# Transformer encoder layer: attention, pooling heads, feed-forward, gated output

A Trainium2 kernel in Tile, and a series of changes to it. Each change is traced through the code, then its result is given.

The kernel projects twelve 128-token tiles, runs pooled heads and softmax attention, then a feed-forward over three 512-token chunks and a gated output stage. Most matrix products split their float32 operands into high and low parts, and PE, ACT, DVE and Pool follow program order, with semaphores derived from tile accesses. Nearly all large tiles share the 49 slots of one tag, while chunk activations and operands are parked in DRAM tiles such as `h_d`, `mo_d` and `w_d`. Background work is written as generators in the first-in first-out queue `chores`, advanced by `step()`; attention output pieces wait in `fill`. The feed-forward uses seven products per pair of blocks, fed by `feeding`, and scales `hT[c]` by its mean square before and by the reciprocal after.

## The inputs

The reference program's inputs, by name, type and shape:

~~~text
x_prompt: float32 [1, 512, 1024]
x_sample: float32 [1, 1024, 1024]
p_prompt: float32 [1, 1, 512, 256]
p_sample: float32 [1, 1, 1024, 256]
norm_mix_g: float32 [1, 1024]
w_in: float32 [1, 1024, 1280]
q_norm_g: float32 [1, 64]
k_norm_g: float32 [1, 64]
w_pool: float32 [1, 4, 128, 128]
pool_scale: float32 [1, 512]
w_out: float32 [1, 1024, 1024]
norm_mlp_g: float32 [1, 1024]
w_up: float32 [1, 1024, 4096]
w_down: float32 [1, 4096, 1024]
norm_ple_g: float32 [1, 1024]
w_ple_gate: float32 [1, 1024, 1024]
w_ple_proj: float32 [1, 256, 1024]
final_norm_g: float32 [1024]
~~~

## The kernel

This version passes the check below. Parts that the changes do not touch are left out, as marked.

~~~python
import math
from collections import deque
from contextlib import ExitStack
import concourse.bass as bass
import concourse.tile as tile
from concourse import mybir
from concourse._compat import with_exitstack
F32 = mybir.dt.float32
F32R = mybir.dt.float32r
AF = mybir.ActivationFunctionType
ALU = mybir.AluOpType
AX = mybir.AxisListType
PSUM = bass.MemoryType.PSUM
DRAM = bass.MemoryType.DRAM
NOSYNC = mybir.DependencyInfo(mybir.DependencyClass.NoSync, mybir.DependencyReason.DATA)
P = 128
D = 1024
KD = D // P
EPS = 1e-6
NQ, NKV, HD = 8, 2, 64
NH = NQ + NKV
WINDOWS = (2, 4, 8, 16)
PAD = 8
SEQS = ((0, 4), (4, 8))
NT = 12
NF = 32
CH = 512
SLOT = 2 * (CH + 2 * PAD)
NSLOT = 49
@with_exitstack
def encoder_layer(ctx, tc, xT, xn, xr, pT, w1, w2, w_pool, w_out, w_up, w_down, w_gate, w_proj,
# ... lines 32 to 37 left out
        def matmul(*a, **k):
            last_pe[0] = nc.tensor.matmul(*a, **k).ins
        @staticmethod
        def transpose(*a, **k):
            last_pe[0] = nc.tensor.transpose(*a, **k).ins
    def load(dst, src):
        ins = sy.dma_start(dst, src).ins
        if last_pe[0] is not None:
            tc.add_manual_dep(ins, last_pe[0].name, NOSYNC, reason="not before its turn")
    def as32(ap):
        return ap.bitcast(F32)
    def flat(ap):
        return as32(ap).rearrange("p a b -> p (a b)" if len(ap.shape) == 3 else "p a b c -> p (a b c)")
    const = ctx.enter_context(tc.tile_pool(name="const", bufs=1))
    small = ctx.enter_context(tc.tile_pool(name="small", bufs=4))
    slots = ctx.enter_context(tc.tile_pool(name="slots", bufs=NSLOT))
    dram = ctx.enter_context(tc.tile_pool(name="dram", bufs=1, space=DRAM))
    pst = ctx.enter_context(tc.tile_pool(name="pst", bufs=2, space=PSUM))
    eng = mybir.EngineType
    ctx.enter_context(tc.manual_schedule(engines={eng.PE, eng.Activation, eng.DVE, eng.Pool}))
    def slot(shape, dt, name):
        n = math.prod(shape[1:])
        full = slots.tile([P, SLOT], dt, tag="s", name=name)
        v = full[:, 0:n]
        if len(shape) == 3:
            v = v.rearrange("p (a b) -> p a b", a=shape[1])
        elif len(shape) == 4:
            v = v.rearrange("p (a b c) -> p a b c", a=shape[1], b=shape[2])
        return v
    def tp_ps(name):
        return pst.tile([P, CH], F32, tag="tp", name=name)
    def psum_tags(side="left", **tags):
        pool = tc.alloc_tile_pool(name="ps_" + "_".join(tags), bufs=1, space=PSUM, side=side, reuse_waits="tile")
        def get(tag, name):
            return pool.tile([P, tags[tag][0] * CH], F32, tag=tag, name=name, bufs=tags[tag][1])
        return get, pool.release
    mhalf = const.tile([P, NH], F32, name="mhalf")
    gp.memset(mhalf, -0.5)
    def rstd_of(ss, eps, name, n=1):
        r = small.tile([P, NH], F32, tag="rstd", name=name, bufs=6)
        gp.tensor_scalar(r[:, :n], ss[:, :n], eps, None, op0=ALU.add)
        gp.tensor_tensor(r[:, :n], r[:, :n], mhalf[:, :n], op=ALU.pow)
        return r
    def three(a, b):
        return ((a[0], b[0]), (a[0], b[1]), (a[1], b[0]))
    qs_d = [dram.tile([P, NQ * P], F32, name=f"qs_d{t}") for t in range(NT)]
    yT_d = [[dram.tile([P, D], F32, name=f"yT_d{c}_{g}") for g in range(4)] for c in range(3)]
    ps, ps_free = psum_tags(z=(3, 2))
    xt, W1, W2 = {}, {}, {}
    def load_x(t, parts=(slice(0, KD),)):
        raw = slot([P, KD, P], F32, f"xt{t}")
        for part in parts:
            load(raw[:, part], xT[t][:, part])
        return raw
    def split_x(t, raw, part=slice(0, KD)):
        if part.start == 0:
            xt[t] = [slot([P, KD, P], F32R, f"x{t}_{i}") for i in range(2)]
        hi, lo = (x[:, part] for x in xt[t])
        sc.copy(hi, raw[:, part])
        ve.tensor_tensor(lo, raw[:, part], as32(hi), op=ALU.subtract)
    def load_xn(t):
        nat = slot([P, D], F32, f"xn{t}")
        load(nat, xn[t * P:(t + 1) * P, :])
        return nat
    def stat_x(t, nat):
        ss = small.tile([P, 1], F32, tag="ss", name=f"ssx{t}")
        sc.activation(nat, nat, AF.Square, scale=1.0 / math.sqrt(D), accum_out=ss)
        rx[t] = rstd_of(ss, EPS, f"rx{t}")
    rx = {}
    w2raw = {}
    gmix_sb = const.tile([P, KD], F32, name="gmix_sb")
# ... lines 109 to 119 left out
    def split_w(k, raws):
        g = gmix_sb[:, k:k + 1]
        parts = [(raws[0], W1[k]), (raws[1], W2[k])]
        if k == 0:
            parts[:1] = [(raws[0][:, h], [w[:, h] for w in W1[k]]) for h in (slice(0, CH), slice(CH, D))]
        for r, W in parts:
            sc.activation(W[0], r, AF.Copy, scale=g)
            ve.scalar_tensor_tensor(W[1], r, g, as32(W[0]), op0=ALU.mult, op1=ALU.subtract)
# ... lines 128 to 156 left out
    id_sb = const.tile([P, P], F32, name="id_sb")
    load(id_sb, ident)
    gple_sb = const.tile([P, KD], F32, name="gple_sb")
    load(gple_sb, g_ple)
    gmlp_sb = const.tile([P, KD], F32, name="gmlp_sb")
    load(gmlp_sb, g_mlp)
    gfin_sb = const.tile([P, KD], F32, name="gfin_sb")
    load(gfin_sb, g_fin)
    ones_sb = const.tile([P, P], F32R, name="ones_sb")
    gp.memset(as32(ones_sb), 1.0)
    gp.tensor_scalar(ones_sb, as32(ones_sb), 1.0, 1.0, op0=ALU.mult, op1=ALU.mult)
    psc_sb = const.tile([P, 4], F32, name="psc_sb")
    load(psc_sb, p_scale)
    edge_sb = const.tile([P, 4, 2 * PAD], F32, name="edge_sb")
# ... lines 171 to 174 left out
    for nm, g in (("q", q_g), ("k", k_g)):
        graw = small.tile([P, HD], F32, tag="graw", name=f"g{nm}", bufs=2)
# ... lines 177 to 186 left out
    def transpose4(dst, src):
        for i in range(4):
            pe.transpose(dst[:, i * P:(i + 1) * P], src[:, i * P:(i + 1) * P], id_sb)
    zs = {}
    def mm_k(t, k):
        if k == 0:
            zs[t] = ps("z", f"z{t}")
        z = zs[t]
        hi = [(i, j, 0) for j in range(3) for i in range(2)] if k == 0 and t < 2 else [(i, j, 0) for i in range(2) for j in range(3)]
        lo = [(0, j, 1) for j in range(3)]
        for i, j, w_ in (hi[:3] + lo + hi[3:] if k else hi + lo):
            w = W2[k][w_] if j == 2 else W1[k][w_][:, j * CH:(j + 1) * CH]
            pe.matmul(z[:, j * CH:min((j + 1) * CH, 1280)], xt[t][i][:, k, :], w,
                      start=k == 0 and i + w_ == 0, stop=k == KD - 1 and i == 1)
    ks, vs, uT = {}, {}, {}
    def start_chunk(c):
        ks[c] = [slot([P, NKV, CH], F32R, f"ks{c}_{i}") for i in range(2)]
        vs[c] = slot([P, 4, NKV, P], F32R, f"vs{c}")
    def start_u(c):
        two = [slot([P, 2, CH + 2 * PAD], F32, f"uT{c}{i}") for i in range(2)]
        uT[c] = two
        for i in range(2):
            if c != 2:
                gp.memset(two[i][:, :, 0:PAD], 0.0)
            if c != 1:
                gp.memset(two[i][:, :, PAD + CH:], 0.0)
    ev = {}
    def evac(t, s):
# ... lines 215 to 232 left out
        hs = small.tile([P, NH], F32, tag="hs", name=f"hs{t}", bufs=2)
# ... lines 234 to 236 left out
    def rotary(t):
        for _ in rotary_steps(t):
            pass
# ... lines 240 to 252 left out
        def dup(ap):
            return ap.unsqueeze(2).to_broadcast([P, NKV, 2, 32])
# ... lines 255 to 322 left out
    def pool_step():
        while windows:
            try:
                return next(windows[0])
            except StopIteration:
                windows.popleft()
                return
    def pool_product(c, g, dhl):
        py = tp_ps(f"py{c}{g}")
        for i, (w_, d_) in enumerate(three([w[:, g, :] for w in wp], [dhl[:, 0], dhl[:, 1]])):
            pe.matmul(py, w_, d_, start=i == 0, stop=i == 2)
        y = slot([P, 2, CH], F32R, f"y{c}{g}")
        sc.activation(y[:, 0], py, AF.Copy, scale=psc_sb[:, g:g + 1])
        ve.scalar_tensor_tensor(y[:, 1], py, psc_sb[:, g:g + 1], as32(y[:, 0]), op0=ALU.mult, op1=ALU.subtract)
        sy.dma_start(yT_d[c][g], flat(y))
    qsb = {}
    def load_q(t):
        qsb[t] = slot([P, NQ, P], F32R, f"qb{t}")
        load(as32(qsb[t]).rearrange("p h t -> p (h t)"), qs_d[t])
    fill = deque()
    WO = {}
    hT = {}
    def load_wo(k):
        WO[k] = slot([P, D], F32, f"wor{k}")
        load(WO[k], w_out[k * P:(k + 1) * P, :])
    def split_wo(k, e):
        raw, WO[k] = WO[k], [slot([P, D], F32R, f"wo{k}_{i}") for i in range(2)]
        sc.copy(WO[k][0], raw)
        e.tensor_tensor(WO[k][1], raw, as32(WO[k][0]), op=ALU.subtract)
    class Unit:
        def __init__(self, s, t, g):
            self.s, self.t, self.g = s, t, g
            self.t0, self.n = SEQS[s]
            self.nc = self.n // 4
            self.id = f"{t}_{g}"
            self.sums = small.tile([P, 4, 2], F32, tag="sums", name=f"sums{self.id}", bufs=3)
            self.pr, self.S = {}, {}
            self.o = None
            self.pt = {}
        def score(self, j, tag="s"):
            hq, nch = self.g * 4 + j, self.nc
            S = ps(tag, f"S{self.id}{j}") if tag == "s" else tp_ps(f"S{self.id}{j}")
# ... lines 365 to 368 left out
            nm = small.tile([P, 1], F32, tag="nm", name=f"nm{self.id}{j}")
            ve.tensor_reduce(nm, S[:, :nch * CH], axis=AX.X, op=ALU.max, negate=True)
            self.S[j] = S, nm
        def soften(self, j):
            S, nm = self.S.pop(j)
            for c in range(self.nc):
                if j % 2 == 0:
                    self.pr[j // 2, c] = slot([P, 2, CH], F32, f"pr{self.id}{j}{c}")
                sc.activation(self.pr[j // 2, c][:, j % 2], S[:, c * CH:(c + 1) * CH], AF.Exp, bias=nm,
                              accum_out=self.sums[:, j, c:c + 1])
        def norm(self, j):
            rr = small.tile([P, 1], F32, tag="rr", name=f"rr{self.id}{j}")
# ... lines 381 to 388 left out
        def turn(self, kt):
            tp = tp_ps(f"tp{self.id}{kt}")
            c, b = kt // 4, kt % 4
            for j in range(4):
                pe.transpose(tp[:, j * P:(j + 1) * P], self.pr[j // 2, c][:, j % 2, b * P:(b + 1) * P], id_sb)
            self.pt[kt] = tp
        def split(self, kt):
            tp, self.pt[kt] = self.pt[kt], slot([P, 2, CH], F32R, f"pt{self.id}{kt}")
            sc.copy(self.pt[kt][:, 0], tp)
            ve.tensor_tensor(self.pt[kt][:, 1], tp, as32(self.pt[kt][:, 0]), op=ALU.subtract)
        def weigh(self, kt):
            if kt == 0:
                self.o = acc_ps("acc", f"o{self.id}")
            last = kt == self.n - 1
            v, pt = vs[self.t0 // 4 + kt // 4][:, kt % 4, self.g, :], self.pt.pop(kt)
            for i in range(2):
                pe.matmul(self.o, v, pt[:, i], start=kt == 0 and i == 0, stop=last and i == 1)
            return last
        def finish(self):
            g, o = self.g, self.o
            ob = slot([P, D], F32, f"ob{self.id}")
            oc = ob[:, 512:768].rearrange("p (i t) -> p i t", i=2)
            sc.copy(ob[0:HD, 0:512], o[HD:P])
            ov = o.rearrange("p (i e t) -> p i e t", i=2, e=2)
            obv = ob[:, 0:512].rearrange("p (i e t) -> p i e t", i=2, e=2)
            en = ve
            if self.s == 0:
                en = gp
                o2 = slot([P, CH], F32, f"oc{self.id}")
                sc.copy(o2[0:HD], o[0:HD])
                ov = o2.rearrange("p (i e t) -> p i e t", i=2, e=2)
            for e in range(2):
                en.tensor_tensor(oc[e * HD:(e + 1) * HD], ov[0:HD, :, e, :], obv[0:HD, :, e, :], op=ALU.add)
            self.oc = oc
        def join(self):
            g, oc, (p, b) = self.g, self.oc, divmod(self.t, 2)
            if p not in cat:
                cat[p] = [slot([P, 4, 2 * P], F32R, f"cat{p}_{i}") for i in range(2)]
            ch, cl = (x[:, 2 * g:2 * g + 2, b * P:(b + 1) * P] for x in cat[p])
            sc.copy(ch, oc)
            gp.tensor_tensor(cl, oc, as32(ch), op=ALU.subtract)
            if g == NKV - 1 and b == 1:
                ready.extend(heads_out(p))
    prompt, busy, ending = [True], [True], [False]
    cat, yb, ready = {}, {}, []
    chores = deque()
    def wait(n):
        for _ in range(n):
            yield
    def step(n=1):
        while n and chores:
            try:
                next(chores[0])
                n -= 1
            except StopIteration:
                chores.popleft()
    def rsqrt_rows(parts, w, name):
        n = w // P
        ss = tp_ps(f"ss{name}")
        for b in range(n):
            for i, part in enumerate(parts):
                pe.matmul(ss[:, b:b + 1], part[:, b * P:(b + 1) * P], as32(ones_sb[:, 0:1]),
                          start=i == 0, stop=i == len(parts) - 1)
        r = small.tile([P, 4], F32, tag="rs", name=f"rs{name}", bufs=2)
        ve.tensor_scalar(r[:, :n], ss[:, :n], 1.0 / D, EPS, op0=ALU.mult, op1=ALU.add)
        gp.tensor_tensor(r[:, :n], r[:, :n], mhalf[:, :n], op=ALU.pow)
        spread = [P, n, P]
        if len(parts) > 1:
            dg = slot([P, w], F32, f"dg{name}")
            ve.tensor_tensor(dg.rearrange("p (a b) -> p a b", a=n), id_sb.unsqueeze(1).to_broadcast(spread),
                             r[:, :n].unsqueeze(2).to_broadcast(spread), op=ALU.mult)
            bc = tp_ps(f"bc{name}")
            pe.matmul(bc[:, :w], as32(ones_sb), dg, start=True, stop=True)
            return bc[:, :w]
        rh = small.tile([P, 2, 4], F32R, tag="rh", name=f"rh{name}", bufs=2)
        gp.tensor_scalar(rh[:, 0, :n], r[:, :n], 1.0, 1.0, op0=ALU.mult, op1=ALU.mult)
        gp.tensor_tensor(rh[:, 1, :n], r[:, :n], as32(rh[:, 0, :n]), op=ALU.subtract)
        dg = slot([P, 2, w], F32R, f"dg{name}")
        for i in range(2):
            ve.tensor_tensor(dg[:, i].rearrange("p (a b) -> p a b", a=n), id_sb.unsqueeze(1).to_broadcast(spread),
                             as32(rh[:, i, :n]).unsqueeze(2).to_broadcast(spread), op=ALU.mult)
        yield from wait(6 if name == "f20" else 3)
        bc = tp_ps(f"bc{name}")
        for i in range(2):
            pe.matmul(bc[:, :w], ones_sb, dg[:, i], start=i == 0, stop=i == 1)
        return bc[:, :w]
    bcs = {}
    w_d = [dram.tile([P, CH], F32, name=f"w_d{c}") for c in range(3)]
    def lagged(pairs):
        late = None
        for first, second in pairs:
            first()
            if late:
                late()
            late = second
            yield
        late()
    def halves():
        return [slice(0, 1), slice(1, 2)] if busy[0] else [slice(0, 2)]
    def squares(c, nm, out, e):
        acc = slot([P, 2, CH], F32, f"sq{nm}{c}")
        hs = halves()
        for h in hs:
            sc.activation(acc[:, h], hT[c][0][:, h], AF.Square)
        yield
        def pairs():
            for a in range(1, 4):
                sq = slot([P, 2, CH], F32, f"sq{nm}{c}{a}")
                for h in hs:
                    yield (lambda a=a, h=h, sq=sq: sc.activation(sq[:, h], hT[c][a][:, h], AF.Square),
                           lambda h=h, sq=sq: e.tensor_tensor(acc[:, h], acc[:, h], sq[:, h], op=ALU.add))
        yield from lagged(pairs())
        e.tensor_tensor(acc[:, 0], acc[:, 0], acc[:, 1], op=ALU.add)
        out.append(acc)
    def make_m(c, et, el):
        A, B = slice(0, HF), slice(HF, CH)
        acc = slot([P, 2, CH], F32, f"sqm{c}")
        def squares_of(b, m):
            for i in range(2):
                sq = slot([P, 2, CH], F32, f"sqm{c}{b}{i}")
                for h in range(2):
                    out = sq[:, h] if b + i + h else acc[:, 0]
                    yield ((lambda i=i, h=h, out=out: sc.activation(out, m[i][:, h], AF.Square)),
                           (lambda out=out, first=b + i + h == 0: None if first else
                            et.tensor_tensor(acc[:, 0], acc[:, 0], out, op=ALU.add)))
        for b in range(2):
            m = [slot([P, 2, CH], F32, f"m{c}_{2 * i + b}") for i in range(2)]
            for i in range(2):
                load(m[i], h_d[c][2 * i + b])
            yield
            yield from lagged(squares_of(b, m))
            for i in range(2):
                for h in range(2):
                    k = 2 * (2 * i + b) + h
                    sc.activation(m[i][:, h], m[i][:, h], AF.Copy, scale=gmlp_sb[:, k:k + 1])
                yield
            tt = [slot([P, 2, 2, HF], F32, f"t{c}_{b}{i}") for i in range(2)]
            t1, t2, t3, t4 = (tt[i // 2][:, i % 2] for i in range(4))
            b11, b12, b21, b22 = m[0][:, :, A], m[0][:, :, B], m[1][:, :, A], m[1][:, :, B]
            for o, x, y in ((t1, b12, b11), (t2, b22, t1), (t3, b22, b12), (t4, b21, t2)):
                et.tensor_tensor(o, x, y, op=ALU.subtract)
                yield
            def pairs():
                for i, x in ((1, b11), (6, t2), (2, b21), (5, t1), (7, t3), (3, b22), (4, t4)):
                    out = slot([P, 2, 2, HF], F32R, f"mm{c}_{i}{b}")
                    def low_part(i=i, x=x, out=out):
                        el.tensor_tensor(out[:, 1], x, as32(out[:, 0]), op=ALU.subtract)
                        for j in range(2):
                            sy.dma_start(mo_d[c][i][j][:, 2 * b:2 * b + 2], as32(out[:, j]))
                        if c == 0 and b:
                            load_mo(0, i)
                    yield (lambda x=x, out=out: sc.copy(out[:, 0], x)), low_part
            yield from lagged(pairs())
        sh = slot([P, 2, CH], F32R, f"sh{c}")
        sc.copy(sh[:, 0], acc[:, 0])
        el.tensor_tensor(sh[:, 1], acc[:, 0], as32(sh[:, 0]), op=ALU.subtract)
        yield from wait(2)
        bc = tp_ps(f"w{c}")
        for i in range(2):
            pe.matmul(bc, ones_sb, sh[:, i], start=i == 0, stop=i == 1)
        ve.tensor_scalar(acc[:, 1], bc, 1.0 / D, EPS, op0=ALU.mult, op1=ALU.add)
        sy.dma_start(w_d[c], acc[:, 1])
    def load_mo(c, i):
        MO[c, i] = [slot([P, 4, HF], F32R, f"mo{c}_{i}{j}") for j in range(2)]
        for j in range(2):
            load(as32(MO[c, i][j]), mo_d[c][i][j])
    def load_ms(c):
        ws[c] = slot([P, CH], F32, f"w{c}")
        load(ws[c], w_d[c])
    def raise_h(c, e=ve):
        for a in range(4):
            e.tensor_tensor(hT[c][a], hT[c][a], ws[c].unsqueeze(1).to_broadcast([P, 2, CH]), op=ALU.mult)
            yield
    def invert(c):
        for b in range(4):
            w = ws[c][:, b * P:(b + 1) * P]
            ve.reciprocal(w, w)
            yield
        sy.dma_start(w_d[c], ws[c])
    def lower_h(c, e):
        for a in range(4):
            e.tensor_tensor(hT[c][a], hT[c][a], ws[c].unsqueeze(1).to_broadcast([P, 2, CH]), op=ALU.mult)
            yield
    def stat_g(c, e):
        out = []
        yield from squares(c, "g", out, e)
        yield from wait((3, 2, 3)[c])
        bc = yield from rsqrt_rows([out.pop()[:, 0]], CH, f"g{c}")
        if c != 1:
            bcs["t"] = slot([P, 2, CH], F32, f"bcs{c}")
        sc.copy(bcs["t"][:, c % 2], bc)
        bcs[c] = bcs["t"][:, c % 2]
        yield
    MO, ws = {}, {}
    HF = CH // 2
    ORDER = (1, 6, 2, 5, 7, 3, 4)
    mo_d = [{i: [dram.tile([P, 4, HF], F32, name=f"mo_d{c}_{i}{j}") for j in range(2)] for i in ORDER} for c in range(3)]
    def load_pool(c):
        yb[c] = [slot([P, 2, CH], F32R, f"yb{c}{g}") for g in range(4)]
        for g in range(4):
            load(flat(yb[c][g]), yT_d[c][g])
    h_d = {c: [dram.tile([P, 2, CH], F32, name=f"h_d{c}_{a}") for a in range(4)] for c in range(3)}
    away = set()
    def spill(c):
        for a in range(4):
            sy.dma_start(h_d[c][a], hT[c][a])
        away.add(c)
        yield
    def load_h(c, a, src=None):
        hT.setdefault(c, {})[a] = slot([P, 2, CH], F32, f"h{c}{a}")
        load(hT[c][a], xr[c, a] if src is None else src)
        if src is not None:
            away.discard(c)
    def pool_out(c):
        st = {}
        def piece(d, q):
            def go():
                h = hT[c][d // 2][:, d % 2]
                if q == 0:
                    st[d] = (ps if prompt[0] else acc_ps)("pp" if prompt[0] else "acc", f"pp{c}{d}")
                    if d % 2 == 0 and d < KD - 2:
                        load_h(c, d // 2 + 1)
                for g in (2 * q, 2 * q + 1):
                    ws = [w[:, d * P:(d + 1) * P] for w in WO[4 + g]]
                    for i, (w_, y_) in enumerate(three(ws, [yb[c][g][:, 0], yb[c][g][:, 1]])):
                        pe.matmul(st[d], w_, y_, start=g == 0 and i == 0, stop=g == 3 and i == 2)
                if q == 1:
                    ve.tensor_tensor(h, st[d], h, op=ALU.add)
                    if c == 2 and d % 2:
                        sy.dma_start(h_d[c][d // 2], hT[c][d // 2])
                        away.add(c)
            return go
        return [piece(d, q) for d in range(KD) for q in range(2)]
    def heads_out(p):
        c, sl = p // 2, slice(p % 2 * 2 * P, (p % 2 + 1) * 2 * P)
        def piece(d):
            def go():
                assert c not in away
                h = hT[c][d // 2][:, d % 2, sl]
                po = (ps("pp", f"po{p}{d}") if prompt[0] else ps("s", f"po{p}{d}") if ending[0] and (p == 4 or d % 2)
                      else acc_ps("acc", f"po{p}{d}"))[:, 0:2 * P]
                for k in range(4):
                    ws = [w[:, d * P:(d + 1) * P] for w in WO[k]]
                    for i, (w_, x_) in enumerate(three(ws, [x[:, k, :] for x in cat[p]])):
                        pe.matmul(po, w_, x_, start=k == 0 and i == 0, stop=k == 3 and i == 2)
                ve.tensor_tensor(h, po, h, op=ALU.add)
                if d == KD - 1 and p % 2:
                    chores.append(spill(c))
                    if c == 0:
                        chores.append(make_m(0, gp, gp))
            return go
        return [piece(d) for d in range(KD)]
    class Pair:
        def __init__(self, c, g):
            self.c, self.g, self.id = c, g, f"{c}_{g}"
            self.w = {}
        def load_up(self):
            self.raw = [slot([P, D], F32, f"wur{self.id}{i}") for i in range(2)]
            for i in range(2):
                load(self.raw[i], w_up[2 * self.g + i])
        def load_down(self):
            self.dr = [slot([P, D], F32, f"wdr{self.id}{i}") for i in range(2)]
            for i in range(2):
                load(self.dr[i], w_down[(2 * self.g + i) * P:(2 * self.g + i + 1) * P, :])
        def feed(self):
            def split(i, x):
                t = self.w[i] = slot([P, 2, CH], F32R, f"w{self.id}_{i}")
                sc.copy(t[:, 0], x)
                gp.tensor_tensor(t[:, 1], x, as32(t[:, 0]), op=ALU.subtract)
            (a11, a12), (a21, a22) = ((r[:, 0:CH], r[:, CH:D]) for r in self.raw)
            s = [slot([P, 2, CH], F32, f"ws{self.id}{i}") for i in range(2)]
            s1, s2, s3, s4 = s[0][:, 0], s[0][:, 1], s[1][:, 0], s[1][:, 1]
            split(1, a11)
            ve.tensor_tensor(s1, a21, a22, op=ALU.add)
            yield
            ve.tensor_tensor(s2, s1, a11, op=ALU.subtract)
            split(6, s2)
            yield
            split(2, a12)
            yield
            split(5, s1)
            ve.tensor_tensor(s3, a11, a21, op=ALU.subtract)
            yield
            split(7, s3)
            ve.tensor_tensor(s4, a12, s2, op=ALU.subtract)
            yield
            split(3, s4)
# ... lines 676 to 678 left out
        def split_down(self):
            self.wd = [[slot([P, D], F32R, f"wd{self.id}{i}{j}") for j in range(2)] for i in range(2)]
            for i in range(2):
                for h in (slice(0, CH), slice(CH, D)):
                    hi, lo = (x[:, h] for x in self.wd[i])
                    sc.copy(hi, self.dr[i][:, h])
                    (gp, ve)[i].tensor_tensor(lo, self.dr[i][:, h], as32(hi), op=ALU.subtract)
                    yield
        def product(self, i, out, fresh=True):
            w, m = self.w.pop(i), MO[self.c, i]
            for k in range(4):
                ws_ = [w[:, j, k * P:(k + 1) * P] for j in range(2)]
                for j, (w_, m_) in enumerate(three(ws_, [x[:, k, :] for x in m])):
                    pe.matmul(out, w_, m_, start=fresh and k == 0 and j == 0, stop=k == 3 and j == 2,
                              skip_group_check=not fresh)
        def down(self, a):
            pd = ps("d", f"pd{self.id}{a}")
            for e in range(2):
                d = 2 * a + e
                for f in range(2):
                    ws_ = [w[:, d * P:(d + 1) * P] for w in self.wd[f]]
                    for i, (w_, x_) in enumerate(three(ws_, [self.r[f][:, 0], self.r[f][:, 1]])):
                        pe.matmul(pd[:, e * CH:(e + 1) * CH], w_, x_, start=f == 0 and i == 0, stop=f == 1 and i == 2)
            h = hT[self.c][a]
            ve.tensor_tensor(h, pd.rearrange("p (a b) -> p a b", a=2), h, op=ALU.add)
        def run(self, between, after):
            A, B = slice(0, HF), slice(HF, CH)
# ... lines 706 to 710 left out
            def bank(tag, nm):
                return (tp_ps(f"{nm}{self.id}") if tag == "tp" else ps(tag, f"{nm}{self.id}"))[:, 0:HF]
# ... lines 713 to 749 left out
    NG = NF // 2
    pairs = [Pair(c, g) for c in range(3) for g in range(NG)]
    def stream():
        for n, pr in enumerate(pairs):
            for i, _ in enumerate(pr.feed()):
                if i == 3 and n + 1 < len(pairs):
                    pairs[n + 1].load_up()
                yield
# ... lines 758 to 784 left out
    for t in range(2, NT):
        if t % 4 == 0:
            start_chunk(t // 4)
        for k in range(KD):
# ... lines 789 to 805 left out
            if k == 2 and t in (4, 9):
                windows.extend(pool_window(t // 9, g) for g in range(4))
            clock[0] += 1
            if k == 4 and products and products[0][0] <= clock[0] - 6:
                pool_product(*products.pop(0)[1:])
            if k > 1 or t > 5:
                pool_step()
            for go in first.get((t, k), ()):
                go()
        evac(t, 0 if t < 4 else 1)
    if products:
        pool_product(*products.pop(0)[1:])
    ps_free()
    acc_ps, acc_free = psum_tags("right", acc=(1, 2))
    ps, ps_free = psum_tags(s=(1, 2), pp=(1, 2))
    units = [(s, t, g) for s in range(2) for t in range(SEQS[s][0], sum(SEQS[s])) for g in range(NKV)]
    first_sample = 4 * NKV * SEQS[0][1]
    last_rotary = rotary_steps(NT - 1)
    def also(*acts):
        return lambda: [act() for act in acts]
    extras = {3: lambda: turn_u(NT - 1), 18: lambda: turn_qk(NT - 1)}
    for i in range(5):
        extras[6 + i] = lambda: next(last_rotary, None)
    extras[8] = also(lambda: turn_qk(NT - 2), extras[8])
    pools = [pool_out(c) for c in range(3)]
    for c in range(2):
        pools[c][11] = also(pools[c][11], lambda c=c: load_pool(c + 1), lambda c=c: load_h(c + 1, 0))
    def wo_in(k):
        if k:
            split_wo(k - 1, (ve, gp)[k % 2])
        if k < 4:
            load_wo(k)
    for k in range(4):
        pools[2][9 + 2 * k] = also(pools[2][9 + 2 * k], lambda k=k: wo_in(k))
    fill.extend(pools[0] + pools[1] + pools[2] + [lambda: wo_in(4)])
    windows.extend(pool_window(2, g) for g in range(4))
    turning, lag, done = [], [], []
    cur, last = unit, (unit, 1)
    fill.popleft()()
    for at in range(2, 4 * len(units) + 6):
        idx, j = divmod(at, 4)
        if j == 0:
            cur = Unit(*units[idx]) if idx < len(units) else None
            if cur and cur.g == 0 and cur.t + 1 < NT:
                load_q(cur.t + 1)
        ending[0] = at > 4 * len(units)
        if at == first_sample:
            prompt[0] = False
            ps_free()
            ps, ps_free = psum_tags(s=(2, 2))
        if at == 82:
            for a in range(4):
                load_h(2, a, h_d[2][a])
        if at == 94:
            pairs[0].load_up()
        for un_ in done:
            un_.finish()
        joining = done
        if last:
            last[0].soften(last[1])
        fresh = turning.pop(0) if turning else []
        if cur:
            cur.score(j)
        if last:
            last[0].norm(last[1])
            if last[1] == 3:
                n = last[0].n
                turning += [[(last[0], kt) for kt in range(i * n // 4, (i + 1) * n // 4)] for i in range(4)]
        filled = bool(fill) and at >= 3
        if filled:
            done = [un_ for un_, kt in lag if un_.weigh(kt)]
# ... lines 877 to 880 left out
        for un_ in joining:
            un_.join()
        if not filled:
            done = [un_ for un_, kt in lag if un_.weigh(kt)]
        n = 0 if at < 3 else 2 - at % 2 if at < first_sample else 1
        took = n and bool(fill)
        for _ in range(n):
            if fill and (len(fill) > 10 or at < 84 or at >= 4 * len(units)):
                fill.popleft()()
        fill.extend(ready)
        ready.clear()
        lag = fresh
        last = (cur, j) if cur else None
        if at in extras:
            extras[at]()
        if at > 3:
            clock[0] += 1
            if products and products[0][0] < clock[0]:
                pool_product(*products.pop(0)[1:])
            pool_step()
            if at < first_sample:
                pool_step()
            if took or at > 54 or at % 2:
                step()
    for un_ in done:
        un_.finish()
        un_.join()
    fill.extend(ready)
    busy[0] = False
    def steps_of(*acts):
        for act in acts:
            act()
            yield
    while fill:
        fill.popleft()()
        step(2)
        if len(fill) % 2 == 0 and len(fill) < 8:
            next(feeding)
    ps_free()
    acc_free()
    ps, ps_free = psum_tags(d=(2, 2), u=(1, 2))
    WG, WP, gin = {}, {}, {}
    def load_g(q, j):
        WG["r", q, j] = slot([P, 4, 2 * P], F32, f"wgr{q}{j}")
        load(WG["r", q, j], w_gate[j * CH:(j + 1) * CH, q * 2 * P:(q + 1) * 2 * P].rearrange("(k p) d -> p k d", p=P))
    def split_g(d, e):
        if d not in WG:
            WG[d] = [slot([P, KD, P], F32R, f"wg{d}_{i}") for i in range(2)]
        for j in range(2):
            raw = WG["r", d // 2, j][:, :, d % 2 * P:(d % 2 + 1) * P]
            hi, lo = (x[:, 4 * j:4 * j + 4] for x in WG[d])
            sc.copy(hi, raw)
            yield
            e.tensor_tensor(lo, raw, as32(hi), op=ALU.subtract)
            yield
    def load_p(k):
        WP[k] = slot([P, D], F32, f"wpr{k}")
        load(WP[k], w_proj[k * P:(k + 1) * P, :])
    def split_p(k):
        raw, WP[k] = WP[k], [slot([P, D], F32R, f"wpj{k}_{i}") for i in range(2)]
        sc.copy(WP[k][0], raw)
        gp.tensor_tensor(WP[k][1], raw, as32(WP[k][0]), op=ALU.subtract)
    def load_pp(c):
        gin[c, "r"] = slot([P, 2, CH], F32, f"pr{c}")
        load(gin[c, "r"], pT[c])
    def split_pp(c, e):
        raw = gin.pop((c, "r"))
        pp = gin[c, "p"] = [slot([P, 2, CH], F32R, f"pp{c}_{i}") for i in range(2)]
        sc.copy(pp[0], raw)
        e.tensor_tensor(pp[1], raw, as32(pp[0]), op=ALU.subtract)
    def gate_in(c, a):
        hl = [slot([P, 2, CH], F32R, f"hg{c}{a}_{i}") for i in range(2)]
        for h in range(2):
            g = gple_sb[:, 2 * a + h:2 * a + h + 1]
            sc.activation(hl[0][:, h], hT[c][a][:, h], AF.Copy, scale=g)
            ve.scalar_tensor_tensor(hl[1][:, h], hT[c][a][:, h], g, as32(hl[0][:, h]), op0=ALU.mult, op1=ALU.subtract)
        gin[c, a] = hl
    def store_h(c):
        for a in range(4):
            sy.dma_start(hl_d[c][a], hT[c][a])
        yield
    hl_d = [[dram.tile([P, 2, CH], F32, name=f"hl_d{c}_{a}") for a in range(4)] for c in range(2)]
    def put_in(c):
        for a in range(4):
            gate_in(c, a)
            for i in range(2):
                sy.dma_start(hg_d[a][i], flat(gin[c, a][i]))
            del gin[c, a]
            yield
    hg_d = [[dram.tile([P, D], F32, name=f"hg_d{a}{i}") for i in range(2)] for a in range(4)]
    def load_in(c, a):
        gin[c, a] = [slot([P, 2, CH], F32R, f"hg{c}{a}_{i}") for i in range(2)]
        for i in range(2):
            load(flat(gin[c, a][i]), hg_d[a][i])
    def first_weights():
        for j in range(2):
            load_g(0, j)
        load_p(0), load_p(1), load_pp(0)
        yield
        for d in range(2):
            yield from split_g(d, (gp, ve)[d])
        split_p(0)
        yield
        split_p(1)
        yield
        split_pp(0, ve)
    before = None
    for n, pair in enumerate(pairs):
        c, g = pair.c, pair.g
        raising = None
        if g == 0:
            for a in range(4):
                load_h(c, a, h_d[c][a])
            load_ms(c)
            raising = raise_h(c)
        if g == 1:
            chores.append(invert(c))
            if c:
                load_ms(c - 1)
                chores.extend((lower_h(c - 1, ve), stat_g(c - 1, ve), store_h(c - 1)))
            if c == 1:
                chores.append(put_in(0))
            if c < 2:
                chores.append(make_m(c + 1, ve, gp))
        if n == 0:
            pair.load_down()
        splits = pair.split_down()
        def between(i):
            if before:
                before.down(i)
            if i == 1 and n + 1 < len(pairs):
                pairs[n + 1].load_down()
        def after(i):
            next(feeding, None)
            next(splits, None)
            if raising and i != 6:
                next(raising, None)
            if g == NG - 1 and c < 2:
                load_mo(c + 1, i)
            if n == len(pairs) - 1:
                if i == 1:
                    chores.append(first_weights())
                if i in (5, 7, 3, 4):
                    load_in(0, (5, 7, 3, 4).index(i))
            step()
        pair.run(between, after)
        for _ in splits:
            pass
        for _ in raising or ():
            pass
        before = pair
    for a in range(4):
        load_h(0, a, hl_d[0][a])
    for a in range(4):
        before.down(a)
        step(2)
    while chores:
        step()
    ps_free()
    ps, ps_free = psum_tags(g=(1, 6))
    def gate(c, o, w, d, sq):
        cols, tok = slice(d * P, (d + 1) * P), slice(o, o + w)
        a, e = divmod(d, 2)
        pj = ps("g", f"pj{c}{o}{d}")[:, :w]
        for k in range(2):
            ws = [x[:, cols] for x in WP[k]]
            for i, (w_, x_) in enumerate(three(ws, [x[:, k, tok] for x in gin[c, "p"]])):
                pe.matmul(pj, w_, x_, start=k == 0 and i == 0, stop=k == 1 and i == 2)
        step()
        pg = ps("g", f"pg{c}{o}{d}")[:, :w]
        hooks = () if c == 1 and d == KD - 1 or c == 2 and o == 0 else (2, 5) if c == 1 else (3,)
        if c == 0 and d % 2 == 0 and d < KD - 2:
            for j in range(2):
                load_g(d // 2 + 1, j)
        splits = split_g(d + 2, (gp, ve)[d % 2]) if c == 0 and d < KD - 2 else iter(())
        for k in range(KD):
            ws = [x[:, k, :] for x in WG[d]]
            for i, (w_, x_) in enumerate(three(ws, [x[:, k % 2, tok] for x in gin[c, k // 2]])):
                pe.matmul(pg, w_, x_, start=k == 0 and i == 0, stop=k == KD - 1 and i == 2)
            if k in hooks:
                step()
            if k % 2 == 0:
                next(splits, None)
            elif c < 2 and d == KD - 1:
                del gin[c, k // 2]
                gate_in(c + 1, k // 2)
        if d == 0:
            while c not in bcs:
                step()
        s = slot([P, w], F32, f"s{c}{o}{d}")
        h = hT[c][a][:, e, tok]
        ve.tensor_tensor(s, pg, bcs[c][:, tok], op=ALU.mult)
        sc.activation(s, s, AF.Sigmoid)
        ve.tensor_tensor(s, pj, s, op=ALU.mult)
        ve.tensor_tensor(h, h, s, op=ALU.add)
        sc.activation(s, h, AF.Square)
        if o:
            sc.activation(h, h, AF.Copy, scale=gfin_sb[:, d:d + 1])
        if d == 0 or o and d == KD - 1:
            sq.append(s)
        else:
            gp.tensor_tensor(sq[0], sq[0], s, op=ALU.add)
    def finish(c, o, w, sq):
        tok = slice(o, o + w)
        if not o:
            yield from wait((3, 2, 3)[c])
        bc = yield from rsqrt_rows(sq, w, f"f{c}{o}")
        if o:
            for a, part in ((0, slice(0, 1)), (0, slice(1, 2)), (1, slice(0, 2)), (2, slice(0, 2)), (3, slice(0, 2))):
                h = hT[c][a][:, part, tok]
                ve.tensor_tensor(h, h, bc.unsqueeze(1).to_broadcast([P, part.stop - part.start, w]), op=ALU.mult)
                sy.dma_start(y_out[c, a][:, part, tok], h)
            return
        r = slot([P, w], F32, f"fr{c}{o}")
        sc.copy(r, bc)
        for a in range(4):
            for e in range(2):
                h = hT[c][a][:, e, tok]
                ve.scalar_tensor_tensor(h, h, gfin_sb[:, 2 * a + e:2 * a + e + 1], r, op0=ALU.mult, op1=ALU.mult)
            sy.dma_start(y_out[c, a][:, :, tok], hT[c][a][:, :, tok])
            yield
    groups = ((0, 0, CH), (1, 0, CH), (2, 0, CH // 2), (2, CH // 2, CH // 2))
    for c, o, w in groups:
        sq = []
        for d in range(KD):
            if c == 0 and d == 0:
                load_ms(2)
                chores.extend((lower_h(2, ve), stat_g(2, ve)))
            if d == 4 and c < 2:
                load_pp(c + 1)
            if c == 0 and d == 4:
                for a in range(4):
                    load_h(1, a, hl_d[1][a])
            if c < 2 and d == KD - 1:
                split_pp(c + 1, ve)
# ... lines 1116 to 1120 left out
_OUTS = [((3, 4, P, 2, CH), "float32")]
def _unlayout(y):
    y = y.transpose(0, 4, 1, 3, 2).reshape(1, NT * P, D)
    return y[:, :512], y[:, 512:]
# ... lines 1125 to 1129 left out
    def tiles_T(a):
        return a.reshape(NT, P, a.shape[1] // P, P).transpose(0, 3, 2, 1)
# ... lines 1132 to 1135 left out
    def rows(g):
        return np.broadcast_to(g, (P, g.shape[-1]))
# ... lines 1138 to 1164 left out
def kernel(**inputs):
# ... lines 1166 to 1172 left out
    for name, a in _layout(inputs).items():
        a = _np.ascontiguousarray(a)
        arrays[f"in_{name}_dram"] = a
        args.append(nc.dram_tensor(f"in_{name}_dram", a.shape, _mybir.dt.from_np(a.dtype), kind="ExternalInput").ap())
    for i, (shape, dtype) in enumerate(_OUTS):
        dt = _mybir.dt.from_np(_np.dtype(dtype))
        args.append(nc.dram_tensor(f"out_{i}_dram", shape, dt, kind="ExternalOutput").ap())
# ... lines 1180 to 1184 left out
~~~

## The check

Each version is built for the chip and then run in the instruction-level simulator with its race detector on. The run must end, and the outputs must be finite and agree with the reference within bounds. A version can fail by a data race (a PSUM bank conflict among them), a semaphore race, a deadlock, NaN or inf, wrong values, a read of memory that it has not written, or a refusal by the build. The simulator fills memory that was never written with NaN and refuses most reads of bytes that still belong to an earlier tile. Tile gives a tile its slot at its first write; tiles of one tag take their slots in the order in which the code first writes them, while other ready work may be reordered; a deadlock over slots is found when the kernel is built.

## Change 1, to the kernel above

~~~diff
--- before.py
+++ after.py
@@ -502,21 +502,11 @@
         out.append(acc)
     def make_m(c, et, el):
         A, B = slice(0, HF), slice(HF, CH)
-        acc = slot([P, 2, CH], F32, f"sqm{c}")
-        def squares_of(b, m):
-            for i in range(2):
-                sq = slot([P, 2, CH], F32, f"sqm{c}{b}{i}")
-                for h in range(2):
-                    out = sq[:, h] if b + i + h else acc[:, 0]
-                    yield ((lambda i=i, h=h, out=out: sc.activation(out, m[i][:, h], AF.Square)),
-                           (lambda out=out, first=b + i + h == 0: None if first else
-                            et.tensor_tensor(acc[:, 0], acc[:, 0], out, op=ALU.add)))
         for b in range(2):
             m = [slot([P, 2, CH], F32, f"m{c}_{2 * i + b}") for i in range(2)]
             for i in range(2):
                 load(m[i], h_d[c][2 * i + b])
             yield
-            yield from lagged(squares_of(b, m))
             for i in range(2):
                 for h in range(2):
                     k = 2 * (2 * i + b) + h
@@ -535,23 +525,27 @@
                         el.tensor_tensor(out[:, 1], x, as32(out[:, 0]), op=ALU.subtract)
                         for j in range(2):
                             sy.dma_start(mo_d[c][i][j][:, 2 * b:2 * b + 2], as32(out[:, j]))
-                        if c == 0 and b:
-                            load_mo(0, i)
                     yield (lambda x=x, out=out: sc.copy(out[:, 0], x)), low_part
             yield from lagged(pairs())
-        sh = slot([P, 2, CH], F32R, f"sh{c}")
-        sc.copy(sh[:, 0], acc[:, 0])
-        el.tensor_tensor(sh[:, 1], acc[:, 0], as32(sh[:, 0]), op=ALU.subtract)
-        yield from wait(2)
-        bc = tp_ps(f"w{c}")
-        for i in range(2):
-            pe.matmul(bc, ones_sb, sh[:, i], start=i == 0, stop=i == 1)
-        ve.tensor_scalar(acc[:, 1], bc, 1.0 / D, EPS, op0=ALU.mult, op1=ALU.add)
-        sy.dma_start(w_d[c], acc[:, 1])
     def load_mo(c, i):
         MO[c, i] = [slot([P, 4, HF], F32R, f"mo{c}_{i}{j}") for j in range(2)]
         for j in range(2):
             load(as32(MO[c, i][j]), mo_d[c][i][j])
+    def mean_square(c, e=ve):
+        out = []
+        yield from squares(c, "m", out, e)
+        acc = out[0]
+        yield from wait(1)
+        sh = slot([P, 2, CH], F32R, f"sh{c}")
+        sc.copy(sh[:, 0], acc[:, 0])
+        gp.tensor_tensor(sh[:, 1], acc[:, 0], as32(sh[:, 0]), op=ALU.subtract)
+        yield from wait(3)
+        bc = tp_ps(f"w{c}")
+        for i in range(2):
+            pe.matmul(bc, ones_sb, sh[:, i], start=i == 0, stop=i == 1)
+        ve.tensor_scalar(acc[:, 0], bc, 1.0 / D, EPS, op0=ALU.mult, op1=ALU.add)
+        sy.dma_start(w_d[c], acc[:, 0])
+        yield
     def load_ms(c):
         ws[c] = slot([P, CH], F32, f"w{c}")
         load(ws[c], w_d[c])
@@ -633,7 +627,7 @@
                         pe.matmul(po, w_, x_, start=k == 0 and i == 0, stop=k == 3 and i == 2)
                 ve.tensor_tensor(h, po, h, op=ALU.add)
                 if d == KD - 1 and p % 2:
-                    chores.append(spill(c))
+                    chores.extend((mean_square(c, gp), spill(c)))
                     if c == 0:
                         chores.append(make_m(0, gp, gp))
             return go
@@ -858,6 +852,8 @@
                 load_h(2, a, h_d[2][a])
         if at == 94:
             pairs[0].load_up()
+        if at >= 95 and at < 102:
+            load_mo(0, ORDER[at - 95])
         for un_ in done:
             un_.finish()
         joining = done
@@ -900,7 +896,7 @@
             pool_step()
             if at < first_sample:
                 pool_step()
-            if took or at > 54 or at % 2:
+            if took or at < 84 and at % 2:
                 step()
     for un_ in done:
         un_.finish()
~~~

The change takes the mean-square computation out of `make_m` into a new `mean_square` chore queued ahead of `spill`, issues `load_mo(0, i)` at fixed iterations 95 to 101, and alters when the attention loop calls `step()`. Two things are to be checked: whether `make_m(0)` has issued both halves' writes of each `mo_d[0][i]` before its `load_mo`, and whether every `w_d[c]` is written before `load_ms(c)` reads it.

`fill` starts with 49 entries. One is popped before the loop, 43 at iterations 3 to 31 and five at 32 to 36; `heads_out(0)` then takes 37 to 44 and `heads_out(1)` 45 to 52. Its last piece queues `mean_square(0, gp)`, `spill(0)` and `make_m(0)`, with 12, 1 and 28 yields. `low_part` stores half `b = 1` of index 1 in step 12 + 1 + 14 + 7 + 2 = 36.

`step()` runs at 52 and 53, eight times at 55 to 62, four times at 63 to 70, eight times at 71 to 78, three times at 79 to 83, never at 84 to 86, and eight times at 87 to 94. That is 33 steps when `load_mo(0, ORDER[at - 95])` reads `mo_d[0][1]` at 95. Its second half is unwritten, and the six later loads also come before their second halves are stored.

`mean_square(0)` stores `w_d[0]` in step 12, at iteration 65, before `load_ms(0)`; the other chunks queue theirs through the same line. The first place alone breaks: half of `MO[0, 1]` is NaN.

Verdict: it produces NaN or inf.

Result: the version produced NaN or inf.

~~~text
NonfiniteError: mo_d0_10_262 has 65536 nan elements, 50%
~~~

## Change 2, to the kernel above

~~~diff
--- before.py
+++ after.py
@@ -989,8 +989,9 @@
         c, g = pair.c, pair.g
         raising = None
         if g == 0:
-            for a in range(4):
-                load_h(c, a, h_d[c][a])
+            if c:
+                for a in range(4):
+                    load_h(c, a, h_d[c][a])
             load_ms(c)
             raising = raise_h(c)
         if g == 1:
~~~

The change skips the reload of `hT[0]` from `h_d[0]` at the first feed-forward pair, so `raise_h(0)` works on the tiles already in `hT[0]`. Two things are to be checked: whether the four `hT[0]` tiles still hold the values `spill(0)` stored when `raise_h(0)` reads them, and whether the `NSLOT` slots suffice with those four tiles kept live from attention until then.

`spill(0)` only reads `hT[0]`, `make_m(0)` works on copies loaded from `h_d[0]`, and every chunk 0 piece of `heads_out` has run by then. The values stand until `raise_h(0)`.

For the slots, take `split(4)` of unit (1, 10, 1), whose third group is `fresh` at iteration 91. Live are four `hT[0]`, four `hT[2]`, four `cat`, eight `WO`, fourteen `MO[0, i]`, four `ks`, two `vs`, the q tile of `t = 11`, two `pr` of this unit, four `pr` of unit (1, 11, 0), and `acc` and `sh` of `make_m(0)`. The sum is 49, which is `NSLOT`; `hT[1]` is not counted, as its stores on the sync queue can run ahead.

The `pt` tile needs a fiftieth slot. `weigh(4)` waits for it, and behind that on PE stand the `bc` matmul that ends `acc` and `sh`, the `heads_out` pieces and the products on `MO`. `turn(6)` needs one of two `tp` banks, which `split(4)` must free. `hT[0]` waits for `raise_h(0)`, later still. Every holder waits on the copy that waits for them.

Verdict: it deadlocks.

Result: the version deadlocked.

~~~text
DeadlockException: Deadlock detected!
Tile pt10_14_5987 (needed by I-5988, InstTensorCopy from kernel.py::397) is waiting for a slot of tag 's' of pool 'slots' (bufs=49); all of that tag's slots are held by cat4_0_5195, cat4_1_5196, cat5_0_5943, cat5_1_5944, h00_1952, h01_2031, h02_2118, h03_2231, h20_5543, h21_5545, h22_5547, h23_5549, ks1_0_807, ks1_1_808, ks2_0_1404, ks2_1_1405, mo0_10_5671, mo0_11_5672, mo0_20_5766, mo0_21_5767, mo0_30_5900, mo0_31_5901, mo0_40_5950, mo0_41_5951, mo0_50_5811, mo0_51_5812, mo0_60_5716, mo0_61_5717, mo0_70_5855, mo0_71_5856, pr10_101_5677, pr10_121_5772, pr11_000_5859, pr11_001_5861, pr11_020_59 [cut]
If the tiles on a line above must be live at the same time, raise bufs= for their tag or give some of them another tag.
  line 1181, in kernel: with _tile.TileContext(nc) as tc:
~~~

## Change 3, to the kernel above

~~~diff
--- before.py
+++ after.py
@@ -573,7 +573,9 @@
         out = []
         yield from squares(c, "g", out, e)
         yield from wait((3, 2, 3)[c])
-        bc = yield from rsqrt_rows([out.pop()[:, 0]], CH, f"g{c}")
+        yield from spread_g(c, out.pop())
+    def spread_g(c, acc):
+        bc = yield from rsqrt_rows([acc[:, 0]], CH, f"g{c}")
         if c != 1:
             bcs["t"] = slot([P, 2, CH], F32, f"bcs{c}")
         sc.copy(bcs["t"][:, c % 2], bc)
@@ -632,7 +634,10 @@
                     for i, (w_, x_) in enumerate(three(ws, [x[:, k, :] for x in cat[p]])):
                         pe.matmul(po, w_, x_, start=k == 0 and i == 0, stop=k == 3 and i == 2)
                 ve.tensor_tensor(h, po, h, op=ALU.add)
-                if d == KD - 1 and p % 2:
+                if p == 5:
+                    if d % 2:
+                        sy.dma_start(h_d[c][d // 2], hT[c][d // 2])
+                elif d == KD - 1 and p % 2:
                     chores.append(spill(c))
                     if c == 0:
                         chores.append(make_m(0, gp, gp))
~~~

The change moves the tail of `stat_g` into a generator `spread_g`, and replaces chunk 2's `spill` chore with stores to `h_d[2]` issued inside `heads_out` for `p == 5`. Two things are to be checked: whether each `hT[2][d // 2]` is final in both column halves when it is stored, and whether `spread_g` receives the same `acc` and sets `bcs[c]` before `gate` reads it.

Pieces for `p = 4` add into columns 0:256 of `hT[2]` and enter `fill` at iteration 86; those for `p = 5` add into 256:512 and enter after the loop, so they are popped later. Piece `d` touches only `hT[2][d // 2][:, d % 2, sl]`. At odd `d` of `p = 5` both `d - 1` and `d` have added to that tile, and the store, traced after the add, reads the whole tile and depends on all four adds. Stores at `d` = 1, 3, 5, 7 cover the four tiles. The next readers of `h_d[2]` come later: `make_m(2)` is queued at pair 17 and `load_h` runs at pair 32. The dropped `away.add` fed only an assert in `heads_out`, and no chunk 2 piece follows.

`squares` appends one `acc` to `out`; `out.pop()` hands that tile to `spread_g`, which passes the same `acc[:, 0]` to `rsqrt_rows`. `yield from` forwards every yield, so step counts do not move. `bcs[c]` is set by the same line, and `gate` runs `while c not in bcs:` before reading it.

Verdict: it passes the check.

Result: the version passed the check.

## Change 4, to the kernel above

~~~diff
--- before.py
+++ after.py
@@ -1011,9 +1011,11 @@
             if i == 1 and n + 1 < len(pairs):
                 pairs[n + 1].load_down()
         def after(i):
-            next(feeding, None)
-            next(splits, None)
-            if raising and i != 6:
+            if n or i != 4:
+                next(feeding, None)
+            if n or i in (5, 7, 3, 4):
+                next(splits, None)
+            for _ in range(0 if not raising else 1 if c else 0 if i in (1, 6) else 2):
                 next(raising, None)
             if g == NG - 1 and c < 2:
                 load_mo(c + 1, i)
@@ -1048,7 +1050,7 @@
                 pe.matmul(pj, w_, x_, start=k == 0 and i == 0, stop=k == 1 and i == 2)
         step()
         pg = ps("g", f"pg{c}{o}{d}")[:, :w]
-        hooks = () if c == 1 and d == KD - 1 or c == 2 and o == 0 else (2, 5) if c == 1 else (3,)
+        hooks = (1, 3, 6) if o else () if c == 1 and d == KD - 1 or c == 2 and o == 0 else (2, 5) if c == 1 else (3,)
         if c == 0 and d % 2 == 0 and d < KD - 2:
             for j in range(2):
                 load_g(d // 2 + 1, j)
~~~

The change re-paces `after`, with fewer advances of `feeding` and `splits` in the first pair and a different spread of `raising`, and adds `step()` hooks to the last gate group. Two things are to be checked: whether `feeding` has filled `self.w[i]` before each `product` pops it, and whether the `finish` chore's instructions, issued at the new hooks, leave the open `pg` accumulation and second-half columns of `hT[2]` intact.

`fill` enters the `while fill:` loop with at least eight entries, so its length passes 6, 4, 2 and 0 and `next(feeding)` runs four times. Each advance performs one split, in the order of `ORDER`. `after` receives all seven indices, since it alone loads `MO` for chunks 1 and 2. Before product k of pair 0 there are k + 3 splits for k needed; one advance less leaves 7n + k + 2 for 7n + k in pair n. The four yields of `splits` fit the indices 5, 7, 3, 4. `raising` gets two advances at each of five indices, or one at each of seven, for four yields, and both are drained after `pair.run`.

`finish(2, 0, 256, ...)` has 3 + 6 + 4 = 13 yields, against four steps per `d` in the last group. Its matmuls write `tp_ps` tiles of 512 float32, one bank each; the six `g` banks are others. The Trainium skill's page "PSUM — Partial Sum Buffer" says a starting matmul clears bits only in its own bank, so `pg` keeps accumulating. `finish` touches columns 0:256 of `hT[2]`, the open group 256:512.

Verdict: it passes the check.

Result: the version passed the check.

## Change 5, to the kernel above

This one passes the check and is taken as given; later changes start from it.

~~~diff
--- before.py
+++ after.py
@@ -552,6 +552,21 @@
         MO[c, i] = [slot([P, 4, HF], F32R, f"mo{c}_{i}{j}") for j in range(2)]
         for j in range(2):
             load(as32(MO[c, i][j]), mo_d[c][i][j])
+    def mean_square(c, e=ve):
+        out = []
+        yield from squares(c, "m", out, e)
+        acc = out[0]
+        yield from wait(1)
+        sh = slot([P, 2, CH], F32R, f"sh{c}")
+        sc.copy(sh[:, 0], acc[:, 0])
+        gp.tensor_tensor(sh[:, 1], acc[:, 0], as32(sh[:, 0]), op=ALU.subtract)
+        yield from wait(3)
+        bc = tp_ps(f"w{c}")
+        for i in range(2):
+            pe.matmul(bc, ones_sb, sh[:, i], start=i == 0, stop=i == 1)
+        ve.tensor_scalar(acc[:, 0], bc, 1.0 / D, EPS, op0=ALU.mult, op1=ALU.add)
+        sy.dma_start(w_d[c], acc[:, 0])
+        yield
     def load_ms(c):
         ws[c] = slot([P, CH], F32, f"w{c}")
         load(ws[c], w_d[c])
~~~

## Change 6, on top of change 5

~~~diff
--- before.py
+++ after.py
@@ -502,21 +502,11 @@
         out.append(acc)
     def make_m(c, et, el):
         A, B = slice(0, HF), slice(HF, CH)
-        acc = slot([P, 2, CH], F32, f"sqm{c}")
-        def squares_of(b, m):
-            for i in range(2):
-                sq = slot([P, 2, CH], F32, f"sqm{c}{b}{i}")
-                for h in range(2):
-                    out = sq[:, h] if b + i + h else acc[:, 0]
-                    yield ((lambda i=i, h=h, out=out: sc.activation(out, m[i][:, h], AF.Square)),
-                           (lambda out=out, first=b + i + h == 0: None if first else
-                            et.tensor_tensor(acc[:, 0], acc[:, 0], out, op=ALU.add)))
         for b in range(2):
             m = [slot([P, 2, CH], F32, f"m{c}_{2 * i + b}") for i in range(2)]
             for i in range(2):
                 load(m[i], h_d[c][2 * i + b])
             yield
-            yield from lagged(squares_of(b, m))
             for i in range(2):
                 for h in range(2):
                     k = 2 * (2 * i + b) + h
@@ -535,19 +525,8 @@
                         el.tensor_tensor(out[:, 1], x, as32(out[:, 0]), op=ALU.subtract)
                         for j in range(2):
                             sy.dma_start(mo_d[c][i][j][:, 2 * b:2 * b + 2], as32(out[:, j]))
-                        if c == 0 and b:
-                            load_mo(0, i)
                     yield (lambda x=x, out=out: sc.copy(out[:, 0], x)), low_part
             yield from lagged(pairs())
-        sh = slot([P, 2, CH], F32R, f"sh{c}")
-        sc.copy(sh[:, 0], acc[:, 0])
-        el.tensor_tensor(sh[:, 1], acc[:, 0], as32(sh[:, 0]), op=ALU.subtract)
-        yield from wait(2)
-        bc = tp_ps(f"w{c}")
-        for i in range(2):
-            pe.matmul(bc, ones_sb, sh[:, i], start=i == 0, stop=i == 1)
-        ve.tensor_scalar(acc[:, 1], bc, 1.0 / D, EPS, op0=ALU.mult, op1=ALU.add)
-        sy.dma_start(w_d[c], acc[:, 1])
     def load_mo(c, i):
         MO[c, i] = [slot([P, 4, HF], F32R, f"mo{c}_{i}{j}") for j in range(2)]
         for j in range(2):
@@ -873,6 +852,8 @@
                 load_h(2, a, h_d[2][a])
         if at == 94:
             pairs[0].load_up()
+        if at >= 95 and at < 102:
+            load_mo(0, ORDER[at - 95])
         for un_ in done:
             un_.finish()
         joining = done
@@ -915,7 +896,7 @@
             pool_step()
             if at < first_sample:
                 pool_step()
-            if took or at > 54 or at % 2:
+            if took or at < 84 and at % 2:
                 step()
     for un_ in done:
         un_.finish()
~~~

The change removes the mean-square computation and the `load_mo(0, i)` calls from `make_m`, issues those loads at iterations 95 to 101, and alters when the attention loop calls `step()`. Two things are to be checked: whether `make_m(0)` has issued both halves' writes of `mo_d[0][i]` before each `load_mo`, and whether some traced instruction writes `w_d[c]` before `load_ms(c)` reads it.

The last piece of `heads_out(1)` runs at iteration 52: 49 initial entries of `fill` are gone by 36, and two groups of eight follow. It queues `spill(0)` with one yield and `make_m(0)` with 14 per half. The store of half `b = 1` for index 1 falls in step 1 + 14 + 7 + 2 = 24, and the seventh index in step 30. Under the new condition `step()` runs 25 times from 52 to 83 and eight times from 87 to 94, because `took` is true while `fill` holds `heads_out(4)`. Step 30 is at iteration 91, so every `load_mo` from 95 on follows both stores.

For `w_d[c]` three printed stores could matter. The one in `make_m` is removed. The one in `mean_square` is in a generator that nothing calls, since `heads_out` still queues only `spill(c)` and, for chunk 0, `make_m(0, gp, gp)`. The one in `invert` is queued at `g == 1` and writes back `ws[c]`, itself loaded from `w_d[c]` at `g == 0`. `load_ms(0)` in the first pair therefore reads a DRAM tile no instruction has written, and `raise_h(0)` would multiply `hT[0]` by its contents.

Verdict: it produces NaN or inf.

Result: the version produced NaN or inf.

~~~text
NonfiniteError: w_d0_259 has 65536 nan elements, 100%
~~~
